# A change to a kernel

A Trainium2 kernel in Tile for eight cores. Each change is traced through the code before it is run; then its result is given, and at the end why.

## The inputs

From the reference program:

~~~python
D_MODEL = 1024
BATCH = 1
SEQ = 512
DEPTH = 2
HEAD_DIM = 64
MIX_WIDTH = D_MODEL
SB_WIDTH = MIX_WIDTH // 2
SB_HEADS = SB_WIDTH // HEAD_DIM
SSM_WIDTH = MIX_WIDTH - SB_WIDTH
SSM_GROUP = 16
SSM_GROUPS = SSM_WIDTH // SSM_GROUP
SSM_STATE = 64
DSA_HEADS = MIX_WIDTH // HEAD_DIM
DSA_KV_HEADS = 4
DSA_REP = DSA_HEADS // DSA_KV_HEADS
DSA_WIDTH = DSA_HEADS * HEAD_DIM
IDX_HEADS = 8
IDX_DIM = 32
TOPK_MAX = 256
D_FF = 4 * D_MODEL
Q_BLOCK = 128
N_EVEN = (DEPTH + 1) // 2
N_ODD = DEPTH // 2
ALPHA = (2 * DEPTH) ** 0.25
BETA = (8 * DEPTH) ** -0.25
LN_EPS = 1e-5
SB_IN = 3 * SB_WIDTH + SSM_WIDTH
DSA_SIZES = (DSA_WIDTH, DSA_KV_HEADS * HEAD_DIM, DSA_KV_HEADS * HEAD_DIM, IDX_HEADS * IDX_DIM, IDX_DIM, IDX_HEADS)
DSA_IN = sum(DSA_SIZES)
DSA_SPLITS = tuple(int(v) for v in np.cumsum(DSA_SIZES)[:-1])
kernel_name = "hybrid_stickbreak_s5_dsa_deepnorm"
~~~

The reference program's inputs, by name, type and shape, before any split over the cores:

~~~text
x: bfloat16 [1, 512, 1024]
sb_ssm_w_in: bfloat16 [1, 1024, 2048]
ssm_log_dt: bfloat16 [1, 32]
ssm_lam_re: bfloat16 [1, 32, 64]
ssm_lam_im: bfloat16 [1, 32, 64]
ssm_b_re: bfloat16 [1, 32, 64, 16]
ssm_b_im: bfloat16 [1, 32, 64, 16]
ssm_c_re: bfloat16 [1, 32, 16, 64]
ssm_c_im: bfloat16 [1, 32, 16, 64]
ssm_d: bfloat16 [1, 32, 16]
ssm_w_glu: bfloat16 [1, 512, 512]
ssm_b_glu: bfloat16 [1, 512]
sb_ssm_w_out: bfloat16 [1, 1024, 1024]
dsa_w_in: bfloat16 [1, 1024, 1832]
dsa_w_out: bfloat16 [1, 1024, 1024]
ln_mix_g: bfloat16 [2, 1024]
ln_mix_b: bfloat16 [2, 1024]
ln_ffn_g: bfloat16 [2, 1024]
ln_ffn_b: bfloat16 [2, 1024]
mlp_w1: bfloat16 [2, 1024, 4096]
mlp_w2: bfloat16 [2, 4096, 1024]
~~~

## The kernel

This version passes the check below.

~~~python
import math
import ml_dtypes
import numpy as np
import concourse.bass as bass
from concourse import mybir
BF = mybir.dt.bfloat16
F32 = mybir.dt.float32
ALU = mybir.AluOpType
ACT = mybir.ActivationFunctionType
AX = mybir.AxisListType
GROUPS = [list(range(8))]
ALPHA = 4.0 ** 0.25
EPS = 1e-5
NEG = -1e30
MAGIC = 1.5 * 2.0**23
NT = 137
def input_shard_spec():
    m = ("core_a", "core_b", "hbm")
    return {
        "x": (None, m, None),
        "ssm_log_dt": (None, m),
        "ssm_lam_re": (None, m, None),
        "ssm_lam_im": (None, m, None),
        "ssm_b_re": (None, m, None, None),
        "ssm_b_im": (None, m, None, None),
        "ssm_c_re": (None, m, None, None),
        "ssm_c_im": (None, m, None, None),
        "ssm_d": (None, m, None),
        "mlp_w1": (None, None, m),
        "mlp_w2": (None, m, None),
    }
def _consts():
    i = np.arange(128)
    groups = {"i": [], "a": [], "b": [], "s": [], "f": []}
    at = {}
    def add(grp, name, a, top=0):
        rows = 4 if grp == "s" else 128
        full = np.zeros((rows, a.shape[1]), np.float32)
        full[top:top + a.shape[0]] = a
        at[name] = (grp, sum(p.shape[1] for p in groups[grp]), a.shape[1])
        groups[grp].append(full)
    add("i", "ident", np.eye(128))
    add("a", "tri", -(i[:, None] >= i[None, :]).astype(np.float32))
    add("a", "md", np.where(i[:, None] >= i[None, :], NEG, 0.0))
    sel = np.zeros((64, 2, 224))
    for p in range(2):
        for c in range(32):
            sel[32 * p + c, p, 96 + c] = 1
    add("a", "sel", sel.reshape(64, 448), 64)
    gm = np.zeros((64, 2, 64))
    for c in range(64):
        gm[c, c // 16 % 2] = 1
    add("i", "gmask", gm.reshape(64, 128))
    same = (i[:, None] % 64 == i[None, :] % 64).astype(np.float32)
    low, up = (i < 64).astype(np.float32), (i >= 64).astype(np.float32)
    add("b", "ps0", same * low[None, :])
    add("b", "ps1", same * up[None, :])
    add("b", "dup", same)
    add("b", "sh0", same * low[:, None])
    add("b", "sh1", same * up[:, None])
    slopes = (2.0 ** (-8.0 * np.arange(1, 17) / 16)).astype(np.float32)
    hi = slopes.astype(ml_dtypes.bfloat16).astype(np.float32)
    sl = np.zeros((4, 8, 2, 64), np.float32)
    sl[0:2] = hi.reshape(1, 8, 2, 1)
    sl[2:4] = (slopes - hi).reshape(1, 8, 2, 1)
    add("s", "slope", sl.reshape(4, 1024))
    s = np.arange(512)
    add("s", "srow", np.stack([s // 256 * 256, s % 256, s // 256 * 256, s % 256]))
    mult = np.concatenate([np.arange(5), [3, 2, 1, 0], 4 * np.arange(128)])
    add("f", "mult", np.broadcast_to(mult, (128, NT)))
    out = {}
    for g, parts in groups.items():
        dt = np.float32 if g == "f" else ml_dtypes.bfloat16
        out[g] = np.concatenate(parts, axis=1).astype(dt)
    return out, at
def _causal():
    out = np.zeros((8, 128, 256), np.float32)
    for r in range(8):
        for h in range(2):
            s = np.arange(256) + 256 * h
            tt = 64 * r + np.arange(64)
            out[r, 64 * h:64 * h + 64] = np.where(s[None, :] <= tt[:, None], 0.0, NEG)
    return out.astype(ml_dtypes.bfloat16)
def kernel(tc, ins, outs):
    nc = tc.nc
    dv, ac, gp, pe, sy = nc.vector, nc.scalar, nc.gpsimd, nc.tensor, nc.sync
    consts, at = _consts()
    const_d = {g: nc.inline_tensor(a, "kc_" + g) for g, a in consts.items()}
    cm_d = nc.inline_tensor(_causal(), "kc_causal")
    with (
        tc.sbuf_pool(name="w", bufs=1) as W,
        tc.sbuf_pool(name="sb", bufs=1) as S,
        tc.sbuf_pool(name="rot", bufs=2) as R2,
        tc.psum_pool(name="psa", bufs=4) as PA,
        tc.psum_pool(name="psb", bufs=4) as PB,
    ):
        def psa():
            return PA.tile([128, 512], F32, name="pa")
        def psb():
            return PB.tile([128, 512], F32, name="pb")
        def psa_bf():
            return PA.tile([128, 1024], BF, name="pabf", tag="pa")
        def coll_many(sends):
            with tc.collective(replica_groups=GROUPS, shared_outs=[d for d, _, _ in sends], sems=len(sends)) as cc:
                incs = [cc.remote_dma_broadcast_einops(d, a, remote_sem=q, **kw)
                        for q, (d, a, kw) in zip(cc.sems, sends)]
                for q, inc, (d, _, _) in zip(cc.sems, incs, sends):
                    cc.wait_inc(q, inc, acquire=[d])
        def coll(dst, src, **kw):
            coll_many([(dst, src, kw)])
        def after(dma, ins_):
            tc.add_manual_dep(dma.ins, ins_.ins.name,
                              mybir.DependencyInfo(mybir.DependencyClass.Sync, mybir.DependencyReason.DATA),
                              reason="bulk load order")
        def mm(out, lhsT, rhs, start, stop):
            return pe.matmul(out, lhsT, rhs, start=start, stop=stop)
        x0 = S.tile([128, 512], BF, name="x0")
        xd = ins["x"][0]
        sy.dma_start(out=x0[0:64], in_=xd[:, 0:512])
        sy.dma_start(out=x0[64:128], in_=xd[:, 512:1024])
        ctile = {}
        def load_consts(eng, g):
            a = consts[g]
            ctile[g] = W.tile(list(a.shape), F32 if g == "f" else BF, name="kc" + g)
            return eng.dma_start(out=ctile[g][:], in_=const_d[g][:, :])
        def C(name, rows=slice(None)):
            g, o, n = at[name]
            return ctile[g][rows, o:o + n]
        load_consts(ac, "i")
        ident = C("ident")
        ldb = S.tile([128, 2, 2], BF, name="ldb")
        lrb = S.tile([128, 2], BF, name="lrb")
        lib = S.tile([128, 2], BF, name="lib")
        brb = S.tile([128, 2, 2, 16], BF, name="brb")
        ccb = S.tile([64, 2, 64], BF, name="ccb")
        db = S.tile([128, 2], BF, name="db")
        win = W.tile([128, 8, 256], BF, name="win")
        wind = ins["sb_ssm_w_in"][0].rearrange("(k p) c -> p k c", p=128)
        pid = sy.partition_id()
        def load_win(j):
            return sy.dma_start(out=win[:, :, j * 64:(j + 1) * 64], in_=wind[:, :, bass.ds(pid * 64 + j * 512, 64)])
        ac.dma_start(out=ldb[:].rearrange("q p g -> q (p g)"),
                     in_=ins["ssm_log_dt"][0].unsqueeze(0).broadcast_to([128, 4]))
        ac.dma_start(out=lrb[:], in_=ins["ssm_lam_re"][0].rearrange("(p g) n -> (g n) p", g=2))
        gp.dma_start(out=lib[:], in_=ins["ssm_lam_im"][0].rearrange("(p g) n -> (g n) p", g=2))
        load_consts(ac, "f")
        for j in (2, 3, 0, 1):
            load_win(j)
        gp.dma_start(out=brb[:, 0], in_=ins["ssm_b_re"][0].rearrange("(p g) n c -> (g n) p c", g=2))
        gp.dma_start(out=brb[:, 1], in_=ins["ssm_b_im"][0].rearrange("(p g) n c -> (g n) p c", g=2))
        gp.dma_start(out=ccb[:, 0], in_=ins["ssm_c_re"][0].rearrange("g c n -> (g c) n"))
        gp.dma_start(out=ccb[:, 1], in_=ins["ssm_c_im"][0].rearrange("g c n -> (g c) n"))
        for s in range(4):
            sy.dma_start(out=db[32 * s:32 * s + 32], in_=ins["ssm_d"][0].rearrange("(p g) c -> (g c) p", g=2))
        mult = C("mult")
        wglu = S.tile([128, 8, 512], BF, name="wglu", tag="snd")
        bgb = S.tile([128, 512], BF, name="bgb")
        wd = W.tile([128, 8, 1832], BF, name="wd")
        cm = W.tile([128, 256], BF, name="cm")
        wo, w1s, w2s = {}, {}, {}
        def load_wo0():
            wo[0] = W.tile([128, 8, 1024], BF, name="wo0", tag="wo")
            return [sy.dma_start(out=wo[0][:], in_=ins["sb_ssm_w_out"][0].rearrange("(k p) n -> p k n", p=128))]
        def load_wo1():
            wo[1] = W.tile([128, 8, 1024], BF, name="wo1", tag="wo")
            return [sy.dma_start(out=wo[1][:], in_=ins["dsa_w_out"][0].rearrange("(k p) n -> p k n", p=128))]
        lnr = S.tile([32, 128], BF, name="lnr")
        lnt = S.tile([128, 2, 2, 8], F32, name="lnt")
        gbt = S.tile([2, 2, 2, 1024], BF, name="gbt")
        mrow = S.tile([2, 64], BF, name="mrow")
        def load_ln():
            out = [sy.dma_start(out=lnr[16 * i:16 * i + 16], in_=ins[n].rearrange("l (k p) -> (l k) p", p=128))
                   for i, n in enumerate(("ln_mix_g", "ln_ffn_g"))]
            for r, s in enumerate("gb"):
                for i, n in enumerate(("ln_mix_", "ln_ffn_")):
                    out.append(sy.dma_start(out=gbt[r:r + 1, i], in_=ins[n + s][:, :].unsqueeze(0)))
            return out
        def load_w1(l):
            w1s[l] = W.tile([128, 8, 512], BF, name=f"w1_{l}", tag="w1")
            return [sy.dma_start(out=w1s[l][:], in_=ins["mlp_w1"][l].rearrange("(k p) n -> p k n", p=128))]
        def load_w2(l):
            w2s[l] = W.tile([128, 4, 1024], BF, name=f"w2_{l}", tag="w2")
            return [sy.dma_start(out=w2s[l][:], in_=ins["mlp_w2"][l].rearrange("(k p) n -> p k n", p=128))]
        def load_wd(q):
            d = ins["dsa_w_in"][0].rearrange("(k p) n -> p k n", p=128)
            return [sy.dma_start(out=wd[:, 4 * q:4 * q + 4], in_=d[:, 4 * q:4 * q + 4])]
        def gate(ins_, *loads):
            for group in loads:
                for dma in group:
                    after(dma, ins_)
        wz = W.tile([128, 512], BF, name="wz")
        dv.memset(wz[:], 0.0)
        ebd = S.tile([128, 2, 2, 4, 2, 16], BF, name="ebd")
        bp = S.tile([128, 2, 2, 224], BF, name="bp")
        mt = S.tile([128, 2, 4, 128], BF, name="mt")
        ga = S.tile([128, 2, 2, 4, 128], BF, name="ga", tag="ga")
        xp = S.tile([128, 2, 2, 129], BF, name="xp")
        one0 = S.tile([128, 2, 128], F32, name="one0")
        negones = W.tile([128, 128], BF, name="negones")
        avg = W.tile([128, 128], BF, name="avg")
        onesr = W.tile([128, 64], BF, name="onesr")
        epst = W.tile([128, 1], F32, name="epst")
        for z in (ebd, bp, mt, ga):
            dv.memset(z[:], 0.0)
        gp.memset(one0[:], 1.0)
        gp.memset(one0[:, :, 0:1], 0.0)
        dv.memset(xp[:, :, :, 0:1], 0.0)
        dv.memset(negones[:], -1.0)
        dv.memset(epst[:], EPS)
        dv.memset(avg[:], 1.0 / 1024)
        dv.memset(onesr[:], 1.0)
        blk = W.tile([128, 128], BF, name="blk")
        gp.memset(blk[:], 0.0)
        gp.memset(mrow[:], 1.0)
        for h in range(2):
            gp.memset(blk[64 * h:64 * h + 64, 64 * h:64 * h + 64], 1.0)
        mixg = S.tile([128, 8, 64], BF, name="mixg")
        qx = S.tile([128, 8, 128], BF, name="qx")
        def warm(n, rhs=None, dep=None):
            ps = psb()
            for i in range(n):
                m_ = mm(ps[:], wz[:, 0:128], wz[:] if rhs is None else rhs, True, True)
                if dep is not None and i == 0:
                    after(m_, dep)
        def transpose_own(xs, name):
            ps = psa_bf()
            for j in range(4):
                pe.transpose(ps[:, j * 128:(j + 1) * 128], xs[:, j * 128:(j + 1) * 128], ident)
            xt = S.tile([128, 8, 64], BF, name=name)
            return xt, dv.tensor_copy(xt[:].rearrange("p k t -> p (k t)"), ps[:, 0:512])
        def kmap(kp):
            return 4 * (kp % 2) + kp // 2
        def gather_x(xt, name):
            xg = S.tile([128, 4, 8, 2, 64], BF, name=name, tag="xg")
            coll_many([(xg[:, q], xt[:, 2 * q:2 * q + 2, :], dict(repeat="R p k f -> S p R k f"))
                       for q in range(4)])
            return xg
        def layernorm(banks, split, xres, which, l, name, heat):
            tb = S.tile([128, 8, 64], BF, name=name + "_tb", tag="ln_tb")
            d = S.tile([128, 8, 64], F32, name=name + "_d", tag="scC")
            sq = S.tile([128, 8, 64], BF, name=name + "_sq", tag="ln_sq")
            y = S.tile([128, 8, 64], F32, name=name + "_y", tag="scD")
            xo = S.tile([128, 8, 64], BF, name=name)
            hs = [slice(4 * h, 4 * h + 4) for h in range(2)]
            for ps, s in ((banks[0], slice(0, split)), (banks[1], slice(split, 8))):
                dv.scalar_tensor_tensor(tb[:, s], xres[:, s], ALPHA,
                                        ps[:, 0:(s.stop - s.start) * 64].rearrange("p (k t) -> p k t", t=64),
                                        ALU.mult, ALU.add)
                ac.activation(sq[:, s], tb[:, s], ACT.Square)
            pm, pv, pcs = psa(), psa(), [psb(), psb()]
            m2 = S.tile([128, 64], F32, name=name + "_m2", tag="ln_m2")
            lv = S.tile([128, 64], F32, name=name + "_lv", tag="ln_lv")
            rs = S.tile([128, 64], F32, name=name + "_rs", tag="ln_rs")
            for k in range(8):
                mm(pm[:, 0:64], avg[:], tb[:, k, :], k == 0, k == 7)
            for k in range(8):
                mm(pv[:, 0:64], avg[:], sq[:, k, :], k == 0, k == 7)
            warm(4, sq[:].rearrange("p k t -> p (k t)"))
            TT(d[:], tb[:], lnt[:, which, l].unsqueeze(2).broadcast_to([128, 8, 64]), ALU.mult)
            ac.activation(m2[:], pm[:, 0:64], ACT.Square)
            TT(lv[:], pv[:, 0:64], m2[:], ALU.subtract)
            ac.activation(lv[:], lv[:], ACT.Ln, bias=epst[:])
            ac.activation(rs[:], lv[:], ACT.Exp, scale=-0.5)
            dv.scalar_tensor_tensor(mrow[0:1], pm[0:1, 0:64], -1.0, rs[0:1], ALU.mult, ALU.mult)
            for k in range(8):
                n = kmap(k) * 128
                mm(pcs[k // 4][:, k % 4 * 64:k % 4 * 64 + 64], gbt[:, which, l, n:n + 128], mrow[:], True, True)
            warm(heat - 4, sq[:].rearrange("p k t -> p (k t)"))
            for h in range(2):
                TT(y[:, hs[h]], d[:, hs[h]], rs[:].unsqueeze(1).broadcast_to([128, 4, 64]), ALU.mult)
                pc3 = pcs[h][:].rearrange("p (k t) -> p k t", k=8)
                for q in range(2):
                    TT(xo[:, 4 * h + 2 * q:4 * h + 2 * q + 2], y[:, 4 * h + 2 * q:4 * h + 2 * q + 2],
                       pc3[:, 2 * q:2 * q + 2], ALU.add)
            return xo
        def mlp(l, xt, name, hook=None):
            xg = gather_x(xt, name + "_xg")
            w1, w2 = w1s[l], w2s[l]
            acc = [psa() for _ in range(4)]
            for kps in (range(4), range(4, 8)):
                order = [(kp, f) for kp in kps for f in range(4)] if kps[0] == 0 else \
                    [(kp, f) for f in range(4) for kp in kps]
                for kp, f in order:
                    last = mm(acc[f][:], w1[:, kmap(kp), f * 128:(f + 1) * 128], xg[:, kp // 2, :, kp % 2, :],
                              kp == 0, kp == 7)
                    if hook and kp in (0, 4) and f == 0:
                        hook(last, kp)
            ht = S.tile([128, 4, 512], BF, name=name + "_ht", tag="ht")
            for f in range(4):
                rl = R2.tile([128, 512], F32, name="rl")
                ac.activation(rl[:], acc[f][:], ACT.Relu)
                dv.scalar_tensor_tensor(ht[:, f, :], acc[f][:], 0.0, rl[:], ALU.max, ALU.mult)
            snd = S.tile([128, 8, 512], BF, name=name + "_snd", tag="snd")
            rcv = S.tile([128, 8, 8, 64], BF, name=name + "_rcv", tag="rcv")
            with tc.collective(replica_groups=GROUPS, shared_outs=[rcv[:]], sems=8) as cc:
                incs = []
                for c4 in (0, 4):
                    pcs = [psb() for _ in range(4)]
                    order = [(f, c) for f in range(4) for c in range(4)] if c4 == 0 else \
                        [(f, c) for c in range(4) for f in range(4)]
                    for f, c in order:
                        n = kmap(c4 + c) * 128
                        mm(pcs[c][:], w2[:, f, n:n + 128], ht[:, f, :], f == 0, f == 3)
                    for c in range(c4, c4 + 4):
                        if c % 2 == 0:
                            dv.tensor_copy(snd[:, c, :], pcs[c - c4][:])
                        else:
                            ac.copy(snd[:, c, :], pcs[c - c4][:])
                        incs.append(cc.remote_dma_broadcast_einops(
                            rcv[:, :, c, :], snd[:, c, :].rearrange("p (s t) -> p s t", s=8), remote_sem=cc.sems[c],
                            rearrange="R p S t -> S p R t"))
                for c, inc in enumerate(incs):
                    cc.wait_inc(cc.sems[c], inc, acquire=[rcv[:, :, c, :]])
            banks = [psa(), psa()]
            with tc.manual_schedule(engines={mybir.EngineType.PE}):
                for c in range(8):
                    for r in range(8):
                        mm(banks[c // 6][:, c % 6 * 64:c % 6 * 64 + 64], ident, rcv[:, r, c, :],
                           r == 0 and c in (0, 6), r == 7 and c in (5, 7))
                out = layernorm(banks, 6, xt, 1, l, name + "_o", 4 if l else 8)
            return out
        def out_part(banks, o3, wo, ks):
            for c in range(8):
                n = kmap(c) * 128
                for k in ks:
                    pe.matmul(banks[c // 4][:, c % 4 * 64:c % 4 * 64 + 64], wo[:, k, n:n + 128], o3[:, k, :],
                              start=k == 0 and c % 4 == 0, stop=k == 7 and c % 4 == 3)
        TT = dv.tensor_tensor
        warm(7)
        xt0, xcopy = transpose_own(x0, "xt0")
        gate(xcopy, [load_consts(sy, "a")])
        xg0 = gather_x(xt0, "xg0")
        warm(8)
        eng_ = {mybir.EngineType.PE, mybir.EngineType.DVE, mybir.EngineType.Activation, mybir.EngineType.Pool}
        with tc.manual_schedule(engines=eng_):
            def sm(n, name, dt=F32):
                return S.tile([128, n], dt, name=name)
            dt_ = sm(2, "dt_")
            for g in range(2):
                q = slice(64 * g, 64 * g + 64)
                ac.activation(dt_[q], ldb[q, :, g], ACT.Exp)
            lr, li = lrb, lib
            ldt, tu, rn, r1 = sm(2, "ldt"), sm(2, "tu"), sm(2, "rn"), sm(2, "r1")
            TT(ldt[:], lr[:], dt_[:], ALU.mult)
            dv.scalar_tensor_tensor(tu[:], li[:], 1.0 / (2 * math.pi), dt_[:], ALU.mult, ALU.mult)
            dv.tensor_scalar(rn[:], tu[:], MAGIC, MAGIC, ALU.add, ALU.subtract)
            TT(r1[:], tu[:], rn[:], ALU.subtract)
            TWO_PI = 6.283185
            sins = []
            NC = NT - 9
            magic = S.tile([128, 1], F32, name="magic")
            gp.memset(magic[:], MAGIC)
            quarter = S.tile([128, 1], F32, name="quarter")
            gp.memset(quarter[:], 0.25)
            def phases(n, lo, nm, tags, magic=None):
                ph = S.tile([128, 2, 2, n], F32, name="ph" + nm, tag=tags[0])
                phr = S.tile([128, 2, 2, n], F32, name="phr" + nm, tag=tags[1])
                tr_ = S.tile([128, 2, 2, n], F32, name="tr" + nm)
                def build():
                    for p in range(2):
                        for sc in range(2):
                            if magic is None:
                                dv.tensor_scalar(ph[:, p, sc, :], mult[:, lo:lo + n], r1[:, p:p + 1], 0.25 * sc,
                                                 ALU.mult, ALU.add)
                            else:
                                ac.activation(ph[:, p, sc, :], mult[:, lo:lo + n], ACT.Identity,
                                              scale=r1[:, p:p + 1], bias=quarter[:] if sc else 0.0)
                def round_():
                    if magic is None:
                        dv.tensor_scalar(phr[:].rearrange(flat), ph[:].rearrange(flat), MAGIC, MAGIC,
                                         ALU.add, ALU.subtract)
                    else:
                        ac.activation(phr[:].rearrange(flat), ph[:].rearrange(flat), ACT.Identity, bias=magic)
                def frac():
                    if magic is None:
                        TT(ph[:].rearrange(flat), ph[:].rearrange(flat), phr[:].rearrange(flat), ALU.subtract)
                    else:
                        dv.scalar_tensor_tensor(ph[:].rearrange(flat), phr[:].rearrange(flat), MAGIC,
                                                ph[:].rearrange(flat), ALU.subtract, ALU.subtract)
                def sin():
                    sins.append(ac.activation(tr_[:].rearrange(flat), ph[:].rearrange(flat), ACT.Sin,
                                              scale=-TWO_PI if magic is not None else TWO_PI))
                def finish():
                    return build, round_, frac, sin
                return tr_, finish
            flat = "p a b c -> p (a b c)"
            mg = S.tile([128, 2, 9], F32, name="mg")
            for p in range(2):
                ac.activation(mg[:, p, :], mult[:, 0:9], ACT.Exp, scale=ldt[:, p:p + 1])
            trs, finish_s = phases(9, 0, "s", ("phs", "phrs"))
            for step in finish_s():
                step()
            trig, finish_b = phases(NC, 9, "b", ("scA", "scB"), magic[:])
            build_b, phr_b, frac_b, sin_b = finish_b()
            build_b()
            phr_b()
            nr, den, t1, t2, cr, ci = (sm(2, n) for n in ("nr", "den", "t1", "t2", "cr", "ci"))
            TT(den[:], lr[:], lr[:], ALU.mult)
            TT(t1[:], li[:], li[:], ALU.mult)
            TT(den[:], den[:], t1[:], ALU.add)
            dv.reciprocal(den[:], den[:])
            ap_ = S.tile([128, 2, 2, 9], F32, name="ap_")
            TT(ap_[:], trs[:], mg[:].unsqueeze(2).broadcast_to([128, 2, 2, 9]), ALU.mult)
            are1, aim1 = ap_[:, :, 1, 1], ap_[:, :, 0, 1]
            dv.tensor_scalar(nr[:], are1, 1.0, None, ALU.subtract)
            TT(t1[:], nr[:], lr[:], ALU.mult)
            TT(t2[:], aim1, li[:], ALU.mult)
            TT(t1[:], t1[:], t2[:], ALU.add)
            TT(cr[:], t1[:], den[:], ALU.mult)
            TT(t1[:], aim1, lr[:], ALU.mult)
            TT(t2[:], nr[:], li[:], ALU.mult)
            TT(t1[:], t1[:], t2[:], ALU.subtract)
            TT(ci[:], t1[:], den[:], ALU.mult)
            bb = S.tile([128, 2, 2, 16], F32, name="bb")
            u1 = S.tile([128, 2, 16], F32, name="u1")
            crb = cr[:].unsqueeze(2).broadcast_to([128, 2, 16])
            cib = ci[:].unsqueeze(2).broadcast_to([128, 2, 16])
            TT(u1[:], brb[:, 1], cib, ALU.mult)
            TT(bb[:, 0], brb[:, 0], crb, ALU.mult)
            TT(bb[:, 0], bb[:, 0], u1[:], ALU.subtract)
            TT(u1[:], brb[:, 0], cib, ALU.mult)
            TT(bb[:, 1], brb[:, 1], crb, ALU.mult)
            TT(bb[:, 1], bb[:, 1], u1[:], ALU.add)
            frac_b()
            d0 = S.tile([128, 2, 2, 128], F32, name="d0", tag="d0")
            for p in range(2):
                ac.mul(d0[:, p], one0[:], mg[:, p, 4:5])
            sin_b()
            pvu, pqk = psb(), psb()
            pu, pe_, pse = psa(), psa(), psa_bf()
            def pj(acc, c0, kps):
                for kp in kps:
                    r_ = mm(acc[:], win[:, kmap(kp), c0:c0 + 128], xg0[:, kp // 2, :, kp % 2, :], kp == 0, kp == 7)
                return r_
            pj(pvu, 128, range(4))
            cbd = S.tile([64, 2, 2, 64], BF, name="cbd")
            cbd_i = gp.tensor_tensor(cbd[:], ccb[:].unsqueeze(2).broadcast_to([64, 2, 2, 64]),
                                     C("gmask", slice(0, 64)).rearrange("p (g n) -> p g n", g=2).unsqueeze(1)
                                     .broadcast_to([64, 2, 2, 64]), ALU.mult)
            after(cbd_i, xcopy)
            psc = psa_bf()
            for ri in range(2):
                pe.transpose(psc[:, ri * 64:(ri + 1) * 64], cbd[:, ri].rearrange("p g n -> p (g n)"), ident[0:64, 0:64])
            ct = S.tile([128, 2, 2, 32], F32, name="ct")
            ac.copy(ct[:].rearrange(flat), psc[:, 0:128])
            last = pj(pvu, 128, range(4, 8))
            gate(last,
                 [sy.dma_start(out=wglu[64:128], in_=ins["ssm_w_glu"][0].rearrange("(r c) n -> c r n", c=64)),
                  sy.dma_start(out=bgb[64:65], in_=ins["ssm_b_glu"][:, :])],
                 load_ln(), load_wo0())
            vu = S.tile([128, 512], BF, name="vu")
            ac.copy(vu[:], pvu[:])
            after(ac.preload_act_table_set("softplus"), sins[1])
            uT = vu[64:128, :]
            pj(pqk, 0, range(4))
            for p in range(2):
                for s in range(4):
                    o = p * 224 + 96 - 32 * s
                    mm(pu[:, p * 128:(p + 1) * 128], C("sel", slice(64, 128))[:, o:o + 128],
                       uT.rearrange("p (k t) -> p t k", t=4)[:, s, :], s == 0, s == 3)
            uu = S.tile([128, 2, 128], BF, name="uu")
            ac.copy(uu[:].rearrange("p a b -> p (a b)"), pu[:, 0:256])
            eb = S.tile([128, 2, 2, 4, 16], F32, name="eb")
            u2 = S.tile([128, 2, 4, 16], F32, name="u2")
            def a_b(sc, lo, n, w):
                return ap_[:, :, sc, lo:lo + n].unsqueeze(3).broadcast_to([128, 2, n, w])
            def b_b(ri):
                return bb[:, ri].unsqueeze(2).broadcast_to([128, 2, 4, 16])
            u3 = S.tile([128, 2, 4, 16], F32, name="u3")
            for ri, op in ((0, ALU.subtract), (1, ALU.add)):
                TT(u2[:] if ri else u3[:], a_b(0, 5, 4, 16), b_b(1 - ri), ALU.mult)
                TT(eb[:, ri], a_b(1, 5, 4, 16), b_b(ri), ALU.mult)
                for g in range(2):
                    q = slice(64 * g, 64 * g + 64)
                    last = TT(ebd[q, ri, :, :, g, :], eb[q, ri], (u2 if ri else u3)[q], op)
            ebd_last = last
            for ri in range(2):
                dv.tensor_scalar(bp[:, ri, :, 96:128], ebd[:, ri].rearrange("p b s g c -> p b s (g c)")[:, :, 3, :],
                                 1.0 - 2.0 * ri, None, ALU.mult)
            for rp in range(4):
                pe.transpose(pse[:, rp * 128:(rp + 1) * 128],
                             ebd[:, rp // 2, rp % 2].rearrange("p s g c -> p (s g c)"), ident)
            et = S.tile([128, 4, 128], BF, name="et")
            dv.tensor_copy(et[:].rearrange("p a b -> p (a b)"), pse[:, 0:512])
            pj(pqk, 0, range(4, 8))
            for rp in range(4):
                mm(pe_[:, rp * 128:(rp + 1) * 128], et[:, rp, :], uu[:, rp % 2, :], True, True)
            qT = S.tile([64, 512], BF, name="qT")
            ac.activation(qT[:], pqk[0:64, :], ACT.Copy, scale=0.125)
            kT = S.tile([64, 512], BF, name="kT")
            dv.tensor_copy(kT[:], pqk[64:128, :])
            ca = S.tile([128, 2, 2, 5, 32], BF, name="ca")
            v1 = S.tile([128, 2, 5, 32], F32, name="v1")
            v2 = S.tile([128, 2, 5, 32], F32, name="v2")
            def c_b(ri):
                return ct[:, ri].unsqueeze(2).broadcast_to([128, 2, 5, 32])
            GT = gp.tensor_tensor
            dgd = S.tile([128, 2, 128], BF, name="dgd")
            for p in range(2):
                gp.tensor_scalar(dgd[:, p, :], ident, db[:, p:p + 1], None, ALU.mult)
            GT(v1[:], c_b(0), a_b(1, 0, 5, 32), ALU.mult)
            GT(v2[:], c_b(1), a_b(0, 0, 5, 32), ALU.mult)
            GT(ca[:, 0], v1[:], v2[:], ALU.subtract)
            GT(v1[:], c_b(0), a_b(0, 0, 5, 32), ALU.mult)
            GT(v2[:], c_b(1), a_b(1, 0, 5, 32), ALU.mult)
            GT(ca[:, 1], v1[:], v2[:], ALU.add)
            zs, sps = [], []
            for j in range(4):
                z = psb()
                o = 128 * j
                mm(z[:, o:512], kT[:, o:o + 128], qT[:, o:512], True, False)
                mm(z[:, o:o + 128], ident, C("md"), False, True)
                sp = S.tile([128, 512], BF, name=f"sp{j}", tag=f"sp{j}")
                sp_last = ac.activation(sp[:, o:512], z[:, o:512], ACT.Softplus)
                zs.append(z)
                sps.append(sp)
            psv = psa_bf()
            for j in range(4):
                pe.transpose(psv[:, j * 64:(j + 1) * 64], vu[0:64, j * 128:(j + 1) * 128], ident[0:64, 0:64])
            vv = S.tile([128, 4, 64], BF, name="vv")
            ac.copy(vv[:].rearrange("p a b -> p (a b)"), psv[:, 0:256])
            psk = psa()
            for p in range(2):
                mm(psk[:, p * 128:(p + 1) * 128], ident, dgd[:, p, :], True, False)
                first = False
                for s in range(4):
                    for ri in range(2):
                        mm(psk[:, p * 128 + 32 * s:(p + 1) * 128], bp[:, ri, p, 96 - 32 * s:224 - 32 * s],
                           ca[:, ri, p, 0:4 - s, :].rearrange("p a b -> p (a b)"), first, s == 3 and ri == 1)
                        first = False
            for p in range(2):
                gp.tensor_copy(ga[:, :, p, :, 64 + 32 * p:96 + 32 * p], ca[:, :, p, 1:5, :])
            e4 = pe_[:].rearrange("p (r q k) -> p r q k", r=2, q=2)
            m1 = S.tile([128, 2, 2, 128], F32, name="m1", tag="scB")
            m2 = S.tile([128, 2, 2, 128], F32, name="m2", tag="scA")
            zi = S.tile([128, 2, 2, 128], F32, name="zi", tag="scC")
            zo = S.tile([128, 2, 2, 128], F32, name="zo", tag="scD")
            def tab(sc):
                return trig[:, :, sc, :].unsqueeze(2).broadcast_to([128, 2, 2, 128])
            eq = pe_[:].rearrange("p (r q k) -> p q r k", r=2, q=2)
            TT(m1[:], eq, tab(1), ALU.mult)
            TT(m2[:], eq, tab(0), ALU.mult)
            TT(zi[:, :, 0], m1[:, :, 0], m2[:, :, 1], ALU.add)
            TT(zi[:, :, 1], m1[:, :, 1], m2[:, :, 0], ALU.subtract)
            for p in range(2):
                dv.tensor_tensor_scan(zo[:, p].rearrange("p a b -> p (a b)"), d0[:, p].rearrange("p a b -> p (a b)"),
                                      zi[:, p].rearrange("p a b -> p (a b)"), 0.0, ALU.mult, ALU.add)
                gp.tensor_tensor(m2[:, p], zo[:, p], trig[:, p, 0, :].unsqueeze(1).broadcast_to([128, 2, 128]), ALU.mult)
            for p in range(2):
                q = slice(64 + 32 * p, 96 + 32 * p)
                dv.tensor_copy(mt[:, p, :, q], psk[:, p * 128:(p + 1) * 128].rearrange("p (t c) -> p t c", t=4))
            for p in range(2):
                TT(m1[:, p], zo[:, p], trig[:, p, 1, :].unsqueeze(1).broadcast_to([128, 2, 128]), ALU.mult)
            pl = psa_bf()
            pe.transpose(pl[:, 0:32], lnr[:], ident[0:32, 0:32])
            dv.tensor_copy(lnt[:].rearrange("p a l (j h) -> p (a l) j h", j=4),
                           pl[:, 0:32].rearrange("p (a h j) -> p a j h", h=2, j=4))
            after(ac.preload_act_table_set("exp_and_others"), sp_last)
            ws = []
            for j in range(4):
                for jj in range(j, 4):
                    pe.matmul(zs[j][:, 128 * jj:512], C("tri") if jj == j else negones[:], sps[jj][:, 128 * jj:512],
                              start=False, stop=jj == 3, skip_group_check=True)
                w_ = S.tile([128, 512], BF, name=f"wj{j}")
                ac.activation(w_[:, 128 * j:512], zs[j][:, 128 * j:512], ACT.Exp)
                ws.append(w_)
            for p in range(2):
                TT(xp[:, 0, p, 1:129], m1[:, p, 0], m2[:, p, 1], ALU.subtract)
                dv.scalar_tensor_tensor(xp[:, 1, p, 1:129], m1[:, p, 1], -1.0, m2[:, p, 0], ALU.mult, ALU.subtract)
            py = psa()
            terms = [(0, lambda p, t: (mt[:, p, t, :], uu[:, p, :])), (1, lambda p, t: (mt[:, p, t, :], uu[:, p, :]))] + [
                (p, lambda p, t, r=r: (ga[:, r, p, t, :], xp[:, r, p, 0:128])) for p in range(2) for r in range(2)]
            po = psa()
            for n, (p, term) in enumerate(terms):
                if n == 4:
                    for j in range(4):
                        mm(po[0:64, 128 * j:512], vv[:, j, :], ws[j][:, 128 * j:512], j == 0, j == 3)
                for t in range(4):
                    mm(py[:, t * 128:(t + 1) * 128], *term(p, t), n == 0 and t == 0, n == 5 and t == 3)
            mix = S.tile([128, 8, 64], BF, name="mix")
            warm(7, xp[:, :, :, 1:129].rearrange("p a b c -> p (a b) c"))
            ac.activation(mix[64:128].rearrange("p a b -> p (a b)").rearrange("p (k t) -> p t k", t=4),
                          py[64:128].rearrange("p (t k) -> p t k", t=4), ACT.Gelu_apprx_tanh)
            dv.tensor_copy(mix[0:64].rearrange("p a b -> p (a b)"), po[0:64, :])
        coll(mixg[:], mix[:], rearrange="R p S f -> S p R f")
        mo = S.tile([128, 8, 64], BF, name="mo")
        yh = S.tile([128, 4, 64], BF, name="yh", tag="scB")
        pg = psa()
        for c in range(4):
            mm(pg[:, c * 64:(c + 1) * 64], bgb[64:65, c * 128:(c + 1) * 128], onesr[64:65], c == 0, False)
        for c in range(4):
            for r in range(8):
                first = mm(pg[:, c * 64:(c + 1) * 64], wglu[64:128, r, c * 128:(c + 1) * 128], mixg[64:128, r],
                           False, c == 3 and r == 7)
            if c == 0:
                gate(first, load_w1(0), load_w2(0))
        for h in range(2):
            hp = slice(64 * h, 64 * h + 64)
            dv.tensor_scalar(yh[hp], mixg[64:128, h::2], 0.5, None, ALU.mult)
            ac.copy(mo[hp, 0:4], mixg[0:64, h::2])
        th = S.tile([128, 4, 64], F32, name="th", tag="scA")
        tanh = ac.activation(th[:].rearrange("p a b -> p (a b)"), pg[:, 0:256], ACT.Tanh, scale=0.5)
        after(ac.preload_act_table_set("natural_log_exp_and_others"), tanh)
        dv.scalar_tensor_tensor(mo[:, 4:8], th[:], 1.0, yh[:], ALU.add, ALU.mult)
        px = [psa(), psa()]
        out_part(px, mo, wo[0], range(4))
        out_part(px, mo, wo[0], range(4, 8))
        x1 = layernorm(px, 4, xt0, 0, 0, "x1", 12)
        def hook0(i_, kp):
            if kp == 0:
                gate(i_, load_wd(0))
            else:
                gate(i_, load_wd(1), [
                    load_consts(sy, "b"), load_consts(sy, "s"),
                    sy.dma_start(out=cm[:], in_=cm_d[bass.ds(pid, 1)].rearrange("o p s -> (o p) s"))])
        x2 = mlp(0, x1, "m0", hook0)
        vp = S.tile([128, 4, 4, 192], BF, name="vp", tag="ga")
        gp.memset(vp[:], 0.0)
        xt = x2
        def proj(out, lhs, n=64):
            for kp in range(8):
                mm(out, lhs(kmap(kp)), xt[:, kp, :], kp == 0, kp == 7)
        with tc.manual_schedule(engines={mybir.EngineType.PE}):
            ppk = psa()
            proj(ppk[0:32, 0:64], lambda k: wd[:, k, 1792:1824])
            kis = S.tile([32, 64], BF, name="kis")
            ac.copy(kis[:], ppk[0:32, 0:64])
            kig = S.tile([32, 8, 64], BF, name="kig")
            coll(kig[:], kis[:], repeat="R p f -> S p R f")
            pwi = psa()
            for kp in range(8):
                mm(pwi[0:64, 0:8], xt[:, kp, :], wd[:, kmap(kp), 1824:1832], kp == 0, kp == 7)
            wsel = S.tile([128, 4], F32, name="wsel")
            for a in range(2):
                q = slice(64 * a, 64 * a + 64)
                dv.tensor_copy(wsel[q, :], pwi[0:64, 0:8].rearrange("p (h a) -> p a h", a=2)[:, a, :])
            pqi = psa()
            for i in range(2):
                proj(pqi[:, i * 64:(i + 1) * 64], lambda k: wd[:, k, 1536 + i * 128:1664 + i * 128])
            warm(4)
            qit = S.tile([32, 2, 4, 64], BF, name="qit")
            for b in range(4):
                dv.tensor_copy(qit[:, :, b, :], pqi[32 * b:32 * b + 32, 0:128].rearrange("p (i t) -> p i t", i=2))
            wneg, wabs, wsg = (S.tile([128, 4], F32, name=n) for n in ("wneg", "wabs", "wsg"))
            dv.tensor_scalar(wneg[:], wsel[:], -1.0, None, ALU.mult)
            TT(wabs[:], wsel[:], wneg[:], ALU.max)
            dv.tensor_scalar(wsg[:], wsel[:], 0.0, 2.0, ALU.is_ge, ALU.mult)
            dv.tensor_scalar(wsg[:], wsg[:], 1.0, None, ALU.subtract)
            sgn = S.tile([128, 2, 3, 128], BF, name="sgn")
            for i in range(2):
                for m, nm in enumerate(("ps0", "ps1", "dup")):
                    gp.tensor_scalar(sgn[:, i, m, :], C(nm), wsg[:, 2 * i + 1:2 * i + 2], 1.0, ALU.mult, ALU.mult)
            rws = []
            for hp in range(4):
                pr = psb()
                mm(pr[:], qit[:].rearrange("p i b t -> p (i b t)")[:, hp * 128:(hp + 1) * 128],
                   kig[:].rearrange("p r t -> p (r t)"), True, True)
                rw = S.tile([128, 512], BF, name=f"rw{hp}", tag=f"sp{hp}")
                if hp % 2 == 0:
                    dv.tensor_scalar(rw[:], pr[:], 0.0, wsel[:, hp:hp + 1], ALU.max, ALU.mult)
                else:
                    ac.activation(rw[:], pr[:], ACT.Relu, scale=wabs[:, hp:hp + 1])
                rws.append(rw)
            pkv = psa()
            kvs = S.tile([128, 4, 64], BF, name="kvs")
            kvg = S.tile([128, 4, 8, 64], BF, name="kvg")
            def kvproj(i):
                proj(pkv[:, i * 64:(i + 1) * 64], lambda k: wd[:, k, 1024 + i * 128:1152 + i * 128])
            kvproj(0)
            kvproj(1)
            def stat(hp, m):
                return sgn[:, hp // 2, m, :] if hp % 2 else C(("ps0", "ps1", "dup")[m])
            pss = psa()
            mm(pss[:, 0:256], ident, cm[:], True, False)
            for hp in range(4):
                mm(pss[:, 0:256], stat(hp, 0), rws[hp][:, 0:256], False, False)
                mm(pss[:, 0:256], stat(hp, 1), rws[hp][:, 256:512], False, hp == 3)
            kvproj(2)
            kvproj(3)
            ac.copy(kvs[:].rearrange("p a b -> p (a b)"), pkv[:, 0:256])
            coll(kvg[:], kvs[:], repeat="R p k f -> S p k R f")
            ps2 = psa()
            for h in range(2):
                pe.matmul(ps2[:, h * 256:(h + 1) * 256], C(f"sh{h}"), cm[:], start=h == 0, stop=False)
            for hp in range(4):
                mm(ps2[:], stat(hp, 2), rws[hp][:], False, hp == 3)
        sc2 = S.tile([128, 512], F32, name="sc2", tag="scC")
        ac.copy(sc2[:], ps2[:])
        pq = psa()
        for j in range(8):
            proj(pq[:, j * 64:(j + 1) * 64], lambda k: wd[:, k, j * 128:(j + 1) * 128])
        for a in range(2):
            for x in range(2):
                dst = qx[64 * x:64 * x + 64].rearrange("p (b x c) t -> p b x c t", b=2, x=2)
                src = pq[64 * a:64 * a + 64, :].rearrange("p (b x c t) -> p b x c t", b=2, x=2, c=2)
                ac.mul(dst[:, :, x, :, a * 64:(a + 1) * 64], src[:, :, x], 0.125)
        wk = S.tile([128, 256], F32, name="wk")
        top = S.tile([128, 136], F32, name="top")
        dv.memset(top[:, 0:1], 3e38)
        tk = []
        sw = S.tile([128, 129], F32, name="sw")
        mn = S.tile([128, 113], F32, name="mn")
        mr = S.tile([128, 34], F32, name="mr")
        dv.memset(mr[:, 33:34], 0.1 * NEG)
        def swap(a, b):
            for h in range(2):
                dv.tensor_copy(sw[64 * h:64 * h + 64, a:b], top[64 - 64 * h:128 - 64 * h, a:b])
        for r in range(16):
            t8 = top[:, 1 + 8 * r:9 + 8 * r]
            src = pss[:, 0:256] if r == 0 else wk[:]
            tk.append(dv.max(t8, src))
            if r < 15:
                dv.match_replace(wk[:], t8, src, -3e38)
            if r == 13:
                swap(0, 113)
                TT(mn[:, 0:97], top[:, 16:113], sw[:, 112:15:-1], ALU.min)
                dv.tensor_reduce(mr[:, 32:33], mn[:, 0:97], AX.X, ALU.max)
        swap(113, 129)
        TT(mr[:, 0:16], top[:, 0:16], sw[:, 128:112:-1], ALU.min)
        TT(mr[:, 16:32], top[:, 113:129], sw[:, 15::-1], ALU.min)
        thr = S.tile([128, 1], F32, name="thr")
        dv.tensor_reduce(thr[:], mr[:], AX.X, ALU.max)
        pvt = psa_bf()
        for st in range(4):
            for i in range(2):
                o = (st * 2 + i) * 128
                vt = pe.transpose(pvt[:, o:o + 128], kvg[:, 2 + i, 2 * st:2 * st + 2, :].rearrange("p r t -> p (r t)"), ident)
        gate(vt, load_wo1(), load_w1(1), load_w2(1))
        ac.copy(vp[:].rearrange("p s g d -> p (s g) d")[:, :, 64:128],
                pvt[:].rearrange("p (s d) -> p s d", d=64))
        def scores(j, alloc):
            g = j // 2
            pl = alloc()
            x = slice(64 * (g % 2), 64 * (g % 2) + 64)
            mm(pl[:], qx[x, j, :], kvg[x, g // 2].rearrange("p r t -> p (r t)"), True, False)
            mm(pl[:], C("slope", slice(0, 4))[:, j * 128:(j + 1) * 128], C("srow", slice(0, 4)), False, True)
            return pl
        pso = psa()
        pls = [scores(j, psb) for j in range(4)] + [scores(j, psa) for j in range(4, 7)]
        for r in range(9, 16):
            for i in range(3):
                m_ = mm(pso[:], wz[:, 0:128], wz[:], True, True)
                if i == 0:
                    after(m_, tk[r])
        msk = S.tile([128, 512], F32, name="msk", tag="d0")
        dv.tensor_scalar(msk[:], sc2[:], thr[:], NEG, ALU.is_lt, ALU.mult)
        rsum = S.tile([128, 8], F32, name="rsum")
        rcp = S.tile([128, 8], F32, name="rcp")
        dg_ = S.tile([128, 8, 64], BF, name="dg_", tag="scD")
        rbc = S.tile([128, 512], F32, name="rbc", tag="scE")
        ot = S.tile([128, 8, 64], BF, name="ot")
        def values(j, pT):
            n = 0
            for a in range(2):
                for st in range(4):
                    mm(pso[:, j * 64:(j + 1) * 64], vp[:, st, j // 2, 64 - 64 * a:192 - 64 * a],
                       pT[:, st, a * 64:(a + 1) * 64], n == 0, n == 7)
                    n += 1
        def weights(eng, a, b):
            dv.reciprocal(rcp[:, a:b], rsum[:, a:b])
            eng.tensor_tensor(dg_[:, a:b], C("ps0")[:, 0:64].unsqueeze(1).broadcast_to([128, b - a, 64]),
                              rcp[:, a:b].unsqueeze(2).broadcast_to([128, b - a, 64]), ALU.mult)
        def spread(a, b):
            f = slice(a * 64, b * 64)
            prb = PB.tile([128, 512], F32, name="prb", tag="pb")
            mm(prb[:, f], blk[:], dg_[:, a:b].rearrange("p j t -> p (j t)"), True, True)
            ac.copy(rbc[:, f], prb[:, f])
        def weigh(a, b):
            f = slice(a * 64, b * 64)
            TT(ot[:, a:b].rearrange("p j t -> p (j t)"), pso[:, f], rbc[:, f], ALU.mult)
        ps_, pts, pTs = [], [], []
        def flip(j):
            pt = PB.tile([128, 1024], BF, name="pt", tag="pb")
            if j < 2:
                for st in range(4, 8):
                    pe.transpose(pt[:, st * 128:(st + 1) * 128], ident, ident)
            for st in range(4):
                pe.transpose(pt[:, st * 128:(st + 1) * 128], ps_[j][:, st * 128:(st + 1) * 128], ident)
            pts.append(pt)
        def take(j, on_act):
            pT = R2.tile([128, 4, 128], BF, name="pT", bufs=3)
            (ac.copy if on_act else dv.tensor_copy)(pT[:].rearrange("p a b -> p (a b)"), pts[j][:, 0:512])
            pTs.append(pT)
        with tc.manual_schedule(engines={mybir.EngineType.PE, mybir.EngineType.DVE}):
            for j in range(8):
                lg = R2.tile([128, 512], F32, name="lg", tag="rl")
                mx = R2.tile([128, 1], F32, name="mx", bufs=3)
                dv.tensor_tensor_reduce(lg[:], pls[j][:], msk[:], -1.0, 3e38, ALU.add, ALU.min, mx[:])
                p_ = R2.tile([128, 512], BF, name="p_", bufs=3)
                ac.activation(p_[:], lg[:], ACT.Exp, bias=mx[:], scale=-1.0, accum_out=rsum[:, j:j + 1])
                ps_.append(p_)
                if j == 6:
                    weights(gp, 0, 4)
                if j:
                    flip(j - 1)
                if j == 3:
                    pls.append(scores(7, psb))
                if j >= 2:
                    take(j - 2, False)
                    values(j - 2, pTs[j - 2])
            px = [psa(), psa()]
            spread(0, 4)
            flip(7)
            take(6, False)
            values(6, pTs[6])
            weights(dv, 4, 8)
            weigh(0, 4)
            take(7, True)
            values(7, pTs[7])
            spread(4, 8)
            out_part(px, ot, wo[1], range(4))
            weigh(4, 8)
            out_part(px, ot, wo[1], range(4, 8))
        x3 = layernorm(px, 4, x2, 0, 1, "x3", 12)
        x4 = mlp(1, x3, "m1")
        own = S.tile([128, 512], BF, name="own")
        fin = S.tile([128, 2, 8, 256], BF, name="fin", tag="rcv")
        for j in range(4):
            pf = psa_bf()
            pe.transpose(pf[:, 0:128], x4[:, 2 * j:2 * j + 2, :].rearrange("p h t -> p (h t)"), ident)
            (ac.copy if j % 2 else dv.tensor_copy)(own[:, j * 128:(j + 1) * 128], pf[:, 0:128])
        coll_many([(fin[:, j // 2, :, j % 2 * 128:j % 2 * 128 + 128], own[:, j * 128:(j + 1) * 128],
                    dict(repeat="R p f -> S p R f")) for j in range(4)])
        od = outs[0][0].rearrange("(r t) (h q f) -> q h t r f", r=8, h=2, q=2)
        for q in range(2):
            for h in range(2):
                (sy if h else ac).dma_start(out=od[q, h], in_=fin[64 * h:64 * h + 64, q])
~~~

## The check

Each version is built for the chip and then run in the instruction-level simulator with its race detector on. The run must end, and the outputs must be finite and agree with the reference within bounds. A version can fail by a data race, a semaphore race, a deadlock, NaN or inf, wrong values, a read of memory that it has not written, or a refusal by the build. The simulator fills memory that was never written with NaN and refuses most reads of bytes that still belong to an earlier tile. Tile gives a tile its slot at its first write; tiles of one tag take their slots in the order in which the code first writes them, while other ready work may be reordered; a deadlock over slots is found when the kernel is built.

## Change 1, to the kernel above

~~~diff
--- before.py
+++ after.py
@@ -231,9 +231,9 @@
         def kmap(kp):
             return 4 * (kp % 2) + kp // 2
         def gather_x(xt, name):
-            xg = S.tile([128, 4, 8, 2, 64], BF, name=name, tag="xg")
-            coll_many([(xg[:, q], xt[:, 2 * q:2 * q + 2, :], dict(repeat="R p k f -> S p R k f"))
-                       for q in range(4)])
+            xg = S.tile([128, 8, 8, 64], BF, name=name, tag="xg")
+            coll_many([(xg[:, a:b], xt[:, a:b, :], dict(repeat="R p k f -> S p k R f"))
+                       for a, b in ((0, 1), (1, 2), (2, 4), (4, 6), (6, 8))])
             return xg
         def layernorm(banks, split, xres, which, l, name, heat):
             tb = S.tile([128, 8, 64], BF, name=name + "_tb", tag="ln_tb")
@@ -258,9 +258,8 @@
             warm(4, sq[:].rearrange("p k t -> p (k t)"))
             TT(d[:], tb[:], lnt[:, which, l].unsqueeze(2).broadcast_to([128, 8, 64]), ALU.mult)
             ac.activation(m2[:], pm[:, 0:64], ACT.Square)
-            TT(lv[:], pv[:, 0:64], m2[:], ALU.subtract)
-            ac.activation(lv[:], lv[:], ACT.Ln, bias=epst[:])
-            ac.activation(rs[:], lv[:], ACT.Exp, scale=-0.5)
+            dv.scalar_tensor_tensor(lv[:], pv[:, 0:64], EPS, m2[:], ALU.add, ALU.subtract)
+            gp.tensor_scalar(rs[:], lv[:], EPS, -0.5, ALU.max, ALU.pow)
             dv.scalar_tensor_tensor(mrow[0:1], pm[0:1, 0:64], -1.0, rs[0:1], ALU.mult, ALU.mult)
             for k in range(8):
                 n = kmap(k) * 128
@@ -281,7 +280,7 @@
                 order = [(kp, f) for kp in kps for f in range(4)] if kps[0] == 0 else \
                     [(kp, f) for f in range(4) for kp in kps]
                 for kp, f in order:
-                    last = mm(acc[f][:], w1[:, kmap(kp), f * 128:(f + 1) * 128], xg[:, kp // 2, :, kp % 2, :],
+                    last = mm(acc[f][:], w1[:, kmap(kp), f * 128:(f + 1) * 128], xg[:, kp].rearrange("p r t -> p (r t)"),
                               kp == 0, kp == 7)
                     if hook and kp in (0, 4) and f == 0:
                         hook(last, kp)
@@ -430,7 +429,7 @@
             pu, pe_, pse = psa(), psa(), psa_bf()
             def pj(acc, c0, kps):
                 for kp in kps:
-                    r_ = mm(acc[:], win[:, kmap(kp), c0:c0 + 128], xg0[:, kp // 2, :, kp % 2, :], kp == 0, kp == 7)
+                    r_ = mm(acc[:], win[:, kmap(kp), c0:c0 + 128], xg0[:, kp].rearrange("p r t -> p (r t)"), kp == 0, kp == 7)
                 return r_
             pj(pvu, 128, range(4))
             cbd = S.tile([64, 2, 2, 64], BF, name="cbd")
@@ -447,7 +446,7 @@
             gate(last,
                  [sy.dma_start(out=wglu[64:128], in_=ins["ssm_w_glu"][0].rearrange("(r c) n -> c r n", c=64)),
                   sy.dma_start(out=bgb[64:65], in_=ins["ssm_b_glu"][:, :])],
-                 load_ln(), load_wo0())
+                 load_ln(), load_wo0(), load_w1(0))
             vu = S.tile([128, 512], BF, name="vu")
             ac.copy(vu[:], pvu[:])
             after(ac.preload_act_table_set("softplus"), sins[1])
@@ -593,7 +592,7 @@
                 first = mm(pg[:, c * 64:(c + 1) * 64], wglu[64:128, r, c * 128:(c + 1) * 128], mixg[64:128, r],
                            False, c == 3 and r == 7)
             if c == 0:
-                gate(first, load_w1(0), load_w2(0))
+                gate(first, load_w2(0))
         for h in range(2):
             hp = slice(64 * h, 64 * h + 64)
             dv.tensor_scalar(yh[hp], mixg[64:128, h::2], 0.5, None, ALU.mult)
~~~

### Trace

1. The hunks, in order.
 - `gather_x`: `xg` goes from `[128, 4, 8, 2, 64]` to `[128, 8, 8, 64]` BF, same tag "xg". Four sends of two chunks become five sends over the slices (0,1), (1,2), (2,4), (4,6), (6,8); the collective's `sems` goes from 4 to 5.
 - `layernorm`: `TT(lv…)`, `Ln` and `Exp` are replaced by a DVE `scalar_tensor_tensor` (add EPS, subtract m2) and a GpSimd `tensor_scalar` (max EPS, pow -0.5) from `lv` to `rs`.
 - `mlp`: the moving operand becomes `xg[:, kp].rearrange("p r t -> p (r t)")`.
 - `pj`: the same rewrite on `xg0`.
 - First `gate(last, …)`: `load_w1(0)` is added after `load_wo0()`.
 - Second gate: `load_w1(0)` is removed, `load_w2(0)` stays.

2. Size and layout of `xg`. Old bytes per partition: 4·8·2·64·2 = 8192. New: 8·8·64·2 = 8192. The slot of tag "xg" does not grow. Old element (q, R, k, f) sat at q·1024 + R·128 + k·64 + f; the new element (kp, R, t) sits at kp·512 + R·64 + t. Every reader of the tile is `mlp` or `pj`, and both are rewritten. `xg[:, kp]` is `[128, 8, 64]`, and flattening r and t gives 512 contiguous columns, r-major. The old operand `xg[:, kp // 2, :, kp % 2, :]` was `[128, 8, 64]` with r outer and t inner. The column order is therefore the same, token 64r + t.

3. The send. For (2,4), the destination `xg[:, 2:4]` is `[128, 2, 8, 64]`, dims p, k, R, f; the source is `xt[:, 2:4, :]`, dims p, k, f. Does the pattern "R p k f -> S p k R f" name this order? Yes: p=128, k=2, R=8, f=64. The same string is used by `coll(kvg[:], kvs[:], repeat="R p k f -> S p k R f")`, with `kvg` `[128, 4, 8, 64]` and `kvs` `[128, 4, 64]`, so a destination with R inside k is an expressed form. For (0,1), k=1: `xg[:, 0:1]` keeps the dimension as a slice, so the rank stays 4. Runs become 64 elements = 128 bytes instead of a 256-byte pair; this costs speed only. The Trainium skill's DMA page says that under 512 B a transfer does read-modify-write. Could that damage neighbouring bytes written by another core? Sends of 128 bytes per (p, k, R) already occur in the `kvg` collective, and `rcv[:, :, c, :]` likewise has 128-byte runs from eight cores, adjacent pieces coming from different sends. Those layouts have the same grain, so the new pieces are no finer than any already in use.

4. Semaphores. `coll_many` passes `sems=len(sends)` = 5, and zips `cc.sems`, `incs` and `sends`, so send i increments sem i and `wait_inc` i acquires destination i. The mlp collective already asks for `sems=8`, so 5 is below a count in use. Does a matmul of kp=1 wait on the right piece? Slices 0:1 and 1:2 are disjoint, and kp 2..3, 4..5, 6..7 each lie in one acquired slice; all eight chunks are covered once. `shared_outs` lists five disjoint access patterns of one tile, as four did. Tag "xg" has bufs=1: `xg0`, `m0_xg`, `m1_xg` in turn, each read by the matmuls before the next is written, with the collective handling readiness on peers exactly as the count-free call states. No wait depends on the number 4.

5. Alignment of the TensorE reads: `xg[:, kp]` starts at kp·1024 bytes, dim 0 is one tile row, the free dim 512 columns. Output `acc[f][:]` is `[128, 512]` F32, one bank. In `mlp`, first trip kp=0, f=0 has start; kp=7 has stop. The weight index is `kmap(kp)` as before, and chunk kp of `xt` is unchanged in place. `pj` first trip kp=0, middle kp=4, last kp=7 likewise. This closes on the shapes.

6. The new DVE line: `dv.scalar_tensor_tensor(lv[:], pv[:, 0:64], EPS, m2[:], ALU.add, ALU.subtract)` computes (pv + EPS) - m2. Its operands are PSUM `pv` and SBUF `m2`, so there is one PSUM tensor input, which the Trainium skill's PSUM page permits. Output is F32 SBUF. Value: var + EPS, the same quantity that `Ln` received through `bias=epst[:]`. Argument order matches `scalar_tensor_tensor(tb, xres, ALPHA, ps, mult, add)`, which is (in0 op0 scalar) op1 in1.

7. The new GpSimd line: `gp.tensor_scalar(rs[:], lv[:], EPS, -0.5, ALU.max, ALU.pow)`. Operands `lv` and `rs` are both `S.tile([128, 64], F32)`, in SBUF, so GpSimd's lack of a PSUM port does not bite. Does it give 1/sqrt(var + EPS)? max(lv, EPS) with lv ≥ EPS up to rounding is lv; the power -0.5 gives the inverse square root. A value slightly below EPS, even a negative one, is lifted to EPS, so pow meets no negative base and gives at most 316. Is `pow` an operation GpSimd's `tensor_scalar` takes? The kernel uses `gp.tensor_scalar` only with mult; the Trainium skill does not say which ALU operations GpSimd has. Two immediates with two ops is the form of the `sgn` line and of `dv.tensor_scalar(rn…, MAGIC, MAGIC, …)`. The legality of `pow` there remains the open point.

8. Who uses `rs` next: `dv.scalar_tensor_tensor(mrow[0:1], pm[0:1, 0:64], -1.0, rs[0:1], …)` and `TT(y…, rs[:]…)`, both DVE, dependent on a Pool write; Tile generates that semaphore from the access history. In `mlp` the layernorm runs inside `manual_schedule(engines={PE})`, which fixes PE order only. PE order there: pm, pv, warm, pcs. The pcs matmuls read `mrow`, which depends on Pool, DVE and ACT work, none of which waits on later PE work. Pool work ahead of it: `gp.memset(vp…)` is code-later and waits on "ga" readers that finished long before. No cycle.

9. Activation tables. `Ln` and `Exp` leave `layernorm`; `Square` and the `Relu`s remain, and the explicit `ac.preload_act_table_set("natural_log_exp_and_others")` still runs after `tanh`. The skill's ScalarE page says cheap functions appear in every set and that a missing function is normally covered by a back-end load before the activation. The later `Exp` in the attention loop is in that preloaded set. `epst` keeps its memset but loses its reader; an unread tile is harmless to values.

10. The move of `load_w1(0)`. It is called now within `with tc.manual_schedule(engines=eng_)`, where `eng_` holds PE, DVE, Activation and Pool; the DMA is on `sy`, not in that set, as are `load_ln()` and `load_wo0()`. `w1s[0]` gets tag "w1", bufs=1: first write w1_0, then `load_w1(1)` at `gate(vt, …)`. The order of first writes is unchanged. `mlp(0)` reads `w1s[0]` after it exists in the dict. Tag "w1" has only these two tiles, so no other tile holds the slot earlier. W pools are resident, so an earlier load takes no extra bytes. `after(dma, last)` makes the DMA wait on the pvu matmul, which depends on `xg0` and `win`; neither needs w1.

11. Could the early w1 load block the sync queue ahead of something it depends on? `last` is the kp=7 pvu matmul; the SP queue entries before it are the x, `win`, `db` and constant "a" loads. The `wglu` load shares tag "snd", with `wglu` first in it, and is in the same gate already. The remaining gate returns `[load_w2(0)]` as a single group, which `for group in loads` and `for dma in group` iterate correctly.

12. Numerics. `rs` previously passed through Ln and Exp tables; the power form is at least comparable, and it feeds bf16 outputs. The top-k selection may shift by small rounding, but such shifts lie at bf16 scale for `x1` and `x2` already.

13. Weighing. No race, hang or index fault follows from the steps. The riskiest access is the re-laid `xg[:, kp]` against the five sends; the identical pattern string with matching `[p, k, R, f]` dims closes it. What remains is GpSimd's acceptance of `ALU.pow`, on which the printed lines are silent; a refusal by the build is the likeliest alternative. The forecast is a pass.

Verdict before the run: it passes the check (chance of passing: 83 in 100).

### Result

The version was refused by the build.

~~~text
AssertionError: tensor_scalar on nc.gpsimd: op0=max and op1=pow must each be one of bypass, add, subtract, mult, max, min, is_equal, is_gt, is_ge, is_le, is_lt, the Pool engine's TENSOR_SCALAR op set (neuron-cc: NCC_IXCG966 "Instruction engine check failed (Pool)"; a bit-vector op pair is a Vector-engine-only form there, NCC_IBIR766). not_equal and the bit-vector ops run on nc.vector.tensor_scalar; divide, pow, mod and abs_max on neither engine's tensor_scalar
~~~

## Trying a fix

Step 7 left open whether GpSimd takes `ALU.pow`, and the run settles it. The message names `tensor_scalar on nc.gpsimd` with `op0=max and op1=pow`. In the change that is `gp.tensor_scalar(rs[:], lv[:], EPS, -0.5, ALU.max, ALU.pow)` in `layernorm`. `max` is in the printed list of allowed operations and `pow` is not, so the second operation is the fault. The message also excludes `pow` from `nc.vector.tensor_scalar`, so swapping `gp` for `dv` would be refused too. The other `gp.tensor_scalar` lines use only `mult`. A repair can supply (var + EPS) to the power -0.5 from operations already accepted. `lv` now holds var + EPS, so `Ln` without a bias, then `Exp` with scale -0.5, gives `rs`. This keeps the fused DVE line and restores only the refused step.

~~~diff
--- before.py
+++ after.py
@@ -260,5 +260,6 @@
             ac.activation(m2[:], pm[:, 0:64], ACT.Square)
             dv.scalar_tensor_tensor(lv[:], pv[:, 0:64], EPS, m2[:], ALU.add, ALU.subtract)
-            gp.tensor_scalar(rs[:], lv[:], EPS, -0.5, ALU.max, ALU.pow)
+            ac.activation(lv[:], lv[:], ACT.Ln)
+            ac.activation(rs[:], lv[:], ACT.Exp, scale=-0.5)
             dv.scalar_tensor_tensor(mrow[0:1], pm[0:1, 0:64], -1.0, rs[0:1], ALU.mult, ALU.mult)
             for k in range(8):
~~~

No `pow` remains, and both activations have forms that the passing kernel used. EPS enters once, in the DVE line, so `Ln` receives the same positive quantity up to rounding. No tile or byte is added. What the refusal may have hidden is the five-way send with a chunk dimension of 1 and the earlier `load_w1(0)`. The slices cover all eight chunks once, and "w1" keeps its order of first writes, so a pass is likely. Chance of passing: 86 in 100.

The patched version passed the check.

The pass confirms that with `pow` gone the build accepts the version; it was not run on a chip. The patch cures the fault, giving up the move of `rs` off ScalarE and the clamp; `ALU.max` with EPS on `lv` before `Ln` could keep the clamp. The forecast's "both activations have forms that the passing kernel used" is false for `Ln`, which had `bias=epst[:]`. The send and load hunks passed only together.

## Why change 1 failed

An engine's instruction takes only the ALU operations in its set. The rule comes from the builder's assertion, and it stops the build where `layernorm` is first traced, for `x1`. Before the change the inverse square root came from `Ln` and `Exp` on ScalarE, so no `tensor_scalar` had to compute a power.

On a chip. The build refuses this version, so no program exists and nothing reaches a chip.

The trace in hindsight. Step 7 is where the trace went wrong. It asked the right question, "Is `pow` an operation GpSimd's `tensor_scalar` takes?", yet step 13 let the open point stand as a minor risk and forecast a pass. The printed code gave warning: every `tensor_scalar` on either engine uses mult, add, subtract, max, `is_ge` or `is_lt`, and nothing else in the kernel uses `pow`.

Step 7 was also wrong that the `sgn` line has two immediates: it takes the per-partition operand `wsg[:, 2 * i + 1:2 * i + 2]` and the immediate 1.0. The two-immediate form does match the `rn` line on `dv`, but that shows the operand form and says nothing of the operation.

Step 3 applied the 512 B figure to a worry about neighbouring bytes and closed it by resemblance to `kvg`. The refusal settles nothing about the `xg` layout, though the patched version keeps that layout and passed. Step 8's account of Pool work ahead is loose: in code order `gp.memset(vp[:], 0.0)` comes after the layernorms of `x1` and `mlp(0)` and before those of `x3` and `mlp(1)`, so in that order it is ahead of the new call only in the second layer, though ready work may be reordered.

To carry over. When a change gives an instruction an ALU operation that the kernel does not already use in that instruction on that engine, check that operation against the set accepted for that instruction on that engine, separately from the operand form. For `tensor_scalar`, `pow` is refused on both GpSimd and VectorE; `Ln` followed by `Exp` with scale -0.5 on ScalarE gives the same power.
